# A change to a kernel

A Trainium2 kernel in Tile. Each change is traced through the code before it is run; then its result is given, and at the end why.

## The inputs

From the reference program:

~~~python
D_MODEL = 1024
BATCH = 1
SEQ = 256
DEPTH = 4
HEAD_DIM = 64
ROT_DIM = HEAD_DIM // 4
ROPE_THETA = 500000.0
N_MIXERS = 3
A_HEADS = D_MODEL // HEAD_DIM
A_KV_HEADS = 4
A_WINDOW = 128
WIN_BLK = 128
B_HEADS = D_MODEL // HEAD_DIM
B_GROUPS = ((128, 1), (512, 4), (2048, 16))
C_HEADS = D_MODEL // HEAD_DIM
MOBA_BLOCK = 256
MOBA_TOPK = 3
MOBA_QCHUNK = 16
D_FF = ((8 * D_MODEL + 3 * 256 - 1) // (3 * 256)) * 256
DN_ALPHA = (2 * DEPTH) ** 0.25
DN_BETA = (8 * DEPTH) ** -0.25
LN_EPS = 1e-5
NEG = -1e30
DEPTH_2 = 2
MEM_TOKENS = 256
N_BRANCH = 4
BRANCH_DIM = 512
CONV_DIM = 512
CONV_WIDTH = 3
DSA_HEADS = 8
DSA_HEAD_DIM = 64
IDX_HEADS = 8
IDX_DIM = 64
TOPK_MAX = 256
Q_BLOCK = 128
HG_HEADS = 4
HG_DK = 128
HG_DV = 128
HG_CHUNK = 64
MEM_HEADS = 4
MEM_HEAD_DIM = 128
ROT_DIM_2 = DSA_HEAD_DIM // 4
FFN_DIM = ((8 * D_MODEL // 3 + 255) // 256) * 256
EPS = 1e-6
IN_COLS = sum(SPLIT_SIZES)
_drawn_inputs = setup_inputs
def setup_inputs(seed=0):
    out = dict(first_inputs(seed))
    for name, value in second_inputs(seed + 1).items():
        if name != "x":
            out[name + "_2"] = value
    return out
def setup_inputs(seed=0):
    import zlib
    import numpy as np
    out = dict(_drawn_inputs(seed))
    spreads = {}
    factors = {'a_b_qkv': 2.876,
     'a_sinks': 5.562,
     'dsa_q_norm_2': 8.0,
     'dsa_k_norm_2': 8.0,
     'hgrn_lower_bounds_2': 4.111,
     'hgrn_out_norm_2': 5.581,
     'mem_norm_2': 8.0,
     'mem_q_norm_2': 8.0,
     'mem_k_norm_2': 8.0,
     'norm_ffn_2': 2.752}
    for name, (base, spread) in spreads.items():
        noise = np.random.default_rng([zlib.crc32(name.encode()), seed]).standard_normal(out[name].shape)
        drawn = base * np.exp(spread * noise) if base else spread * noise
        out[name] = __import__('jax').numpy.asarray(drawn.astype(out[name].dtype))
    for name, factor in factors.items():
        out[name] = (out[name] * factor).astype(out[name].dtype)
    return out
~~~

## The kernel

This version passes the check below. Parts that the changes do not touch are left out, as marked.

~~~python
import heapq
from contextlib import ExitStack
import numpy as np
import concourse.bass as bass
import concourse.tile as tile
from concourse import bacc, bass_utils, mybir
F32 = mybir.dt.float32
F32R = mybir.dt.float32r
I32 = mybir.dt.int32
AF = mybir.ActivationFunctionType
ALU = mybir.AluOpType
AX = mybir.AxisListType
P = 128
S = 256
D = 1024
NT = S // P
KT = D // P
HD = 64
DFF = 2816
DEPTH = 4
DEPTH_2 = 2
ALPHA = float((2 * DEPTH) ** 0.25)
LN_EPS = 1e-5
EPS = 1e-6
NEG = -1e30
RAW = 4
WSP = 8
SLACK = 150.0
PELAT = 200.0
SB = 217
PV = 135
LAGS = {"a": 4, "bc": 3, "out": 5, "ffn": 2, "end": 6, "in": 5, "out2": 3}
ENDCH = 4
HOT = "iq"
ORD = ("idx", "iq", "dq", "mq", "cx", "cc", "cb")
BC = 2
LOW = 0
LNS = ("bn", "bn")
AUTO = -200.0
OCT = 1
QUADS = 2
SCA = 600.0
SCN = 2
PTN = 2
MM = 3
XT = 8
PATIENCE = 3000.0
ONLY0 = False
STOCK = 4
SLOTS = 14
class Event:
    def __init__(self, flow):
        self.flow, self.time, self.waiters = flow, None, []
    def set(self, time=None):
        self.time = self.flow.cur if time is None else time
        for g in self.waiters:
            self.flow.at(self.time, g)
        self.waiters = []
class Buf:
    def __init__(self, slots, t):
        self.slots, self.t, self.also = slots, t, None
    def __getitem__(self, k):
        return self.t[k]
    def free(self, time=None):
        f = self.slots.flow
        f.at(f.cur if time is None else time, lambda: self.slots.release(self.t))
        if self.also:
            self.also.free(time)
class Slots:
    def __init__(self, flow, n, make, back=None):
        self.flow, self.n, self.make, self.back, self.waiters = flow, n, make, back, []
    def want(self, *args):
        return (self, args)
    def two(self, *args):
        return (self, (2, args))
    def take(self, args):
        if args and args[0] == 2:
            return [self.take(args[1]) for _ in range(2)] if self.n > 1 else None
        if self.n > 0:
            self.n -= 1
            return Buf(self, self.make(*args))
    def release(self, t):
        if self.back:
            self.back(t)
        self.n += 1
        while self.waiters:
            got = self.take(self.waiters[0][1])
            if got is None:
                break
            self.flow.resume(self.waiters.pop(0)[0], got)
class Flow:
    LAT = 250.0
    def __init__(self):
        self.now = self.cur = 0.0
        self.heap, self.asks, self.seq = [], [], 0
        self.busy = dict(act=0.0, dve=0.0, pool=0.0, dma=0.0)
        self.table = None
        self.idle = {"act": [], "dve": []}
        self.cold, self.spans = True, []
        self.urgent = self.stock = self.lag = 0
        self.soon, self.limit = False, 4
    def at(self, time, what):
        self.seq += 1
        heapq.heappush(self.heap, (time, self.seq, what))
    def spawn(self, gen):
        self.at(self.cur, gen)
    def resume(self, gen, value=None):
        try:
            while True:
# ... lines 110 to 130 left out
                else:
                    slots, args = got
                    if not slots.waiters:
                        value = slots.take(args)
                        if value is not None:
                            continue
                    slots.waiters.append((gen, args))
                return
        except StopIteration:
            pass
    def rank(self, ask):
        r = ask[0]
        if r == (5, 0) and self.lag > self.limit:
            r = (6, 0)
        elif r[0] == 5 and r[1] >= NT and self.soon:
            r = (4, r[1])
        return r, ask[1]
# ... lines 148 to 178 left out
    def op(self, eng, ns):
        end = max(self.busy[eng], self.cur) + ns
        self.busy[eng] = end
        return end + self.LAT
    def act(self, n, table=None):
        ns = n / 1.2 + 120
        if table is not None and table != self.table:
            self.table = table
            ns += 1300
        return self.op("act", ns)
    def dve(self, n):
        return self.op("dve", n / 0.96 + 75)
    def pool(self, n):
        return self.op("pool", n * 2.1 + 120)
    def pe(self, ns):
        while self.spans and self.spans[0][1] < self.now - 3413:
            self.spans.pop(0)
        share = sum(b - max(a, self.now - 3413) for a, b in self.spans) / 3413
        self.cold = share < 0.97 if self.cold else share < 0.35
        if self.cold:
            ns *= 2
        if self.spans and self.spans[-1][1] == self.now:
            self.spans[-1][1] += ns
        else:
            self.spans.append([self.now, self.now + ns])
        self.now += ns
        self.cur = self.now
        return self.now + PELAT
class Parts:
    def __init__(self, h, l, evs=(), levs=()):
        self.h, self.l, self.evs, self.levs = h, l, evs, levs
    def free(self):
        self.h.free()
        self.l.free()
class Piece:
    def __init__(self, flow, srcs):
        self.srcs, self.hready, self.ready, self.users = srcs, Event(flow), Event(flow), NT
        self.buf = None
    def used(self, t):
        f = self.ready.flow
        if self.users == NT:
            f.stock -= 1
        if t < NT:
            f.lag += 1 - 2 * t
        self.users -= 1
        if self.users == 0:
            self.buf.free()
class Net:
    def __init__(self, nc, tc, ctx, t_in, out):
# ... lines 228 to 230 left out
        pool = lambda name, bufs=1, **kw: ctx.enter_context(tc.tile_pool(name=name, bufs=bufs, **kw))
        self.const = pool("const")
        sb, ps = pool("work"), pool("psum", space=bass.MemoryType.PSUM)
        def slots(tag, n, p=sb):
            return Slots(f, n, lambda shape, dt=F32: p.tile(shape, dt, tag=tag, name=self.nm(tag), bufs=n))
        self.raw = slots("raw", RAW)
        wh, wl = slots("wh", WSP), slots("wl", WSP)
        self.wsp = Slots(f, WSP, lambda shape: (wh.make(shape, F32R), wl.make(shape, F32R)))
        self.xs = slots("x", 4)
        self.xT = slots("xT", XT)
        self.bc = slots("bc", BC)
        self.s = slots("s", SLOTS)
        self.sc = self.pieces("sc", SCN)
        self.pT = self.pieces("pT", PTN)
        self.mm = slots("mm", MM, ps)
        self.acc = slots("acc", 8 - MM, ps)
        self.sm = pool("small", 4)
        self.lead = Slots(f, MM - 1, lambda: None)
        self.turns = Slots(f, 2, lambda _: None)
        self.octets = Slots(f, OCT, lambda _: None)
        self.quads = Slots(f, QUADS, lambda _: None)
        self.plan, self.groups, self.rows = [], {}, {}
    def pieces(self, tag, n):
        buf = self.const.tile([P, n * 1560], F32, name=tag)
        def cut(w):
            left = [buf[:, k * w:(k + 1) * w] for k in range(n * 1560 // w)]
            return Slots(self.f, len(left), lambda: left.pop(0), left.append)
        return {w: cut(w) for w in (520, 1560)}
    def room(self, slots, n):
        return slots[520 if n <= 256 else 1560].want()
    def halves(self, sc, n):
        w = 260 if n <= 256 else 780
        return [sc[:, z * w:(z + 1) * w] for z in range(2)]
    def nm(self, s):
        self.n += 1
        return f"{s}_{self.n}"
    def small(self, shape, tag):
        return self.sm.tile(shape, F32, tag=tag, name=self.nm(tag))
    def event(self):
        return Event(self.f)
    def group(self, key, w, *ranges, rows=256):
        g = [Piece(self.f, [w[k:k + rows, a:b].rearrange("(k p) c -> p k c", p=P) for a, b in ranges])
             for k in range(0, w.shape[0], rows)]
        assert key not in self.groups
        self.groups[key] = g
        self.plan += g
    def loader(self):
        nc = self.nc
        for piece in self.plan:
            shape = [P, piece.srcs[0].shape[1], sum(s.shape[2] for s in piece.srcs)]
            raw = yield self.raw.want(shape)
            at = 0
            for src in piece.srcs:
                nc.sync.dma_start(raw[:, :, at:at + src.shape[2]], src)
                at += src.shape[2]
            self.f.spawn(self.split(piece, raw, shape, self.f.op("dma", shape[1] * shape[2] * 1.45) + 1800))
    def split(self, piece, raw, shape, arrival):
        nc, f = self.nc, self.f
        yield arrival
        piece.buf = yield self.wsp.want(shape)
        h, l = piece.buf.t
        yield "act", 1
        nc.scalar.copy(h[:], raw[:])
        end = f.act(shape[1] * shape[2])
        piece.hready.set(end)
        yield end
        yield "dve", 1
        nc.vector.tensor_sub(l[:], raw[:], h[:])
        end = f.dve(shape[1] * shape[2])
        raw.free(end)
        piece.ready.set(end)
        f.stock += 1
    def dense(self, t, xt, key, ps):
        nc, f = self.nc, self.f
        n, pieces = ps.shape[-1], self.groups[key]
        last = 2 * len(pieces) - 1
        left, todo = [3] * len(pieces), [3] * (last + 1)
        waiting, there = [], lambda ev: ev is None or ev.time is not None and ev.time <= f.cur
        count = 0
        def product(a, b, j, k):
            nonlocal count
            count += 1
            nc.tensor.matmul(ps, a[:, k, :], b[:, k % 2, :], start=count == 1, stop=count == 3 * (last + 1))
            f.pe(max(n, 384) / 2.4 + 2.5)
            todo[k] -= 1
            if todo[2 * j] == todo[2 * j + 1] == 0:
                pieces[j].used(t)
        def flush():
            for w in [w for w in waiting if there(w[0])]:
                waiting.remove(w)
                product(*w[1:])
        for j, piece in enumerate(pieces):
            yield piece.hready
            h, l = piece.buf.t
            for k in (2 * j, 2 * j + 1):
                part = lambda evs: evs[k * len(evs) // (last + 1)] if evs else None
                if xt.evs:
                    yield part(xt.evs)
                if len(waiting) > 7:
                    yield waiting[0][0]
                yield "pe", (5, t)
                flush()
                product(xt.h, h, j, k)
                waiting += [(piece.ready, xt.h, l, j, k), (part(xt.levs), xt.l, h, j, k)]
                flush()
        while waiting:
# ... lines 337 to 340 left out
    def phase(self, t, name):
        if t == 0:
            self.f.limit = LAGS[name]
    def proj(self, t, xt, key, n=512):
        lead = None if t == NT - 1 else (yield self.lead.want())
        ps = yield self.mm.want([P, 512])
        ps.also = lead
        end = yield from self.dense(t, xt, key, ps[:, :n])
        return ps, end
    def turn(self, blocks, rank):
        nc = self.nc
        ps = yield self.acc.want([P, 512])
        yield "pe", rank
        for j, b in enumerate(blocks):
            nc.tensor.transpose(ps[:, j * P:(j + 1) * P], b, self.ident[:])
        yield self.f.pe(112 * len(blocks))
        return ps
    def turned(self, blocks, dst, rank):
        n = len(blocks)
        ps = yield from self.turn(blocks, rank)
        p3 = ps[:, :n * P].rearrange("p (j t) -> p j t", j=n)
        busy = self.f.busy
        if max(busy["act"], self.f.cur) < max(busy["dve"], self.f.cur) + AUTO:
            self.nc.scalar.copy(dst, p3)
            end = self.f.act(n * P)
        else:
            self.nc.vector.tensor_copy(dst, p3)
            end = self.f.dve(n * P)
        ps.free(end)
        yield end
    def parts(self, h, l, blocks, rank, hev=None, lev=None):
        n = len(blocks)
        ps = yield from self.turn(blocks, rank)
# ... lines 374 to 385 left out
    def hurry(self, n, t):
        if not ONLY0 or t == 0:
            self.f.urgent += n
    def pair(self, n):
        h = yield self.xT.want([P, KT, P], F32R)
        l = yield self.xT.want([P, KT, P], F32R)
        return Parts(h, l, *([self.event() for _ in range(n)] for _ in range(2)))
    def parts_x(self, x, rank, hurried=False, late=0.0, then=None):
        xt = yield from self.pair(2)
        self.f.spawn(self.parts_2(xt, x, rank, hurried, late, then))
        return xt
    def parts_2(self, xt, x, rank, hurried, late, then):
        for g in range(2):
            yield late * g
            k = slice(4 * g, 4 * g + 4)
            yield from self.parts(xt.h[:, k, :], xt.l[:, k, :],
                                  [x[:, (4 * g + j) * P:(4 * g + j + 1) * P] for j in range(4)], rank,
                                  xt.evs[g], xt.levs[g])
        if hurried:
            self.hurry(-1, rank[1])
        if then:
            then()
    def add_row(self, key, row, n=D):
        self.rows[key] = [self.event(), row, n]
    def load_rows(self):
        for r in self.rows.values():
            b = yield self.bc.want([P, D])
            self.nc.sync.dma_start(b[:, :r[2]], r[1].partition_broadcast(P))
            r.append(b)
            r[0].set(self.f.op("dma", 1500.0) + 2000)
    def row(self, *key):
        r = self.rows[key]
        yield r[0]
        return r[3]
    def setup(self):
# ... lines 421 to 438 left out
        V = nc.vector
# ... lines 440 to 476 left out
    def rotate(self, q, nh, tab):
        eng = self.nc.vector
        a = self.sm.tile([P, 8, 16], F32, tag="ra", name=self.nm("ra"), bufs=2)
        b = self.sm.tile([P, 8, 16], F32, tag="rb", name=self.nm("rb"), bufs=2)
        a, b = a[:, :nh, :], b[:, :nh, :]
        c = tab[:, 0].rearrange("p a e -> p (a e)")[:, None, :].to_broadcast([P, nh, 16])
        eng.tensor_tensor(a, q[:, :, 0:16], c, op=ALU.mult)
        eng.tensor_tensor(b[:, :, 0:8], q[:, :, 8:16], tab[:, 1, 0][:, None, :].to_broadcast([P, nh, 8]), op=ALU.mult)
        eng.tensor_tensor(b[:, :, 8:16], q[:, :, 0:8], tab[:, 1, 1][:, None, :].to_broadcast([P, nh, 8]), op=ALU.mult)
        eng.tensor_tensor(q[:, :, 0:16], a, b, op=ALU.add)
        self.f.dve(nh * 16)
        self.f.dve(nh * 8)
        self.f.dve(nh * 8)
        return self.f.dve(nh * 16) + 300
    def heads(self, t, two, l, m, left):
        nc, f = self.nc, self.f
        nb = len(two[0][2])
        n = nb * P
        sc = yield self.room(self.sc, n)
        scs = self.halves(sc, n)
        w = n
        if two[0][5] is not None:
            w = n + 1
            for head, s in zip(two, scs):
                nc.gpsimd.tensor_copy(s[:, n:w], head[5])
        at = 0
        ends = [0.0, 0.0]
        for j in range(len(two[0][1])):
            both = [head[1][j] for head in two]
            wb = len(both[0][0]) * P
            pss = yield self.acc.two([P, 512])
            yield "pe", (1, t)
            for b in range(len(both[0][0])):
                for head, (ks, _), ps in zip(two, both, pss):
                    g, k = ks[b]
                    nc.tensor.matmul(ps[:, b * P:(b + 1) * P], head[0][g], k, start=True, stop=True)
            yield f.pe(2 * SB * len(both[0][0]))
            for z, (head, (ks, mask), ps, s) in enumerate(zip(two, both, pss, scs)):
                mz = m[:, z:z + 1]
                src, dst = ps[:, :wb], s[:, at:at + wb]
                if len(mask.shape) == 3:
                    src, dst = (x.rearrange("p (g s) -> p g s", g=mask.shape[1]) for x in (src, dst))
                nc.vector.tensor_tensor_reduce(dst, src, mask, -0.125, head[4] if j == 0 else mz,
                                               ALU.add, ALU.min, accum_out=mz)
                ends[z] = f.dve(wb + 40)
                ps.free(ends[z])
            at += wb
        for z, s in enumerate(scs):
            yield ends[z]
            nc.scalar.activation(s[:, :w], s[:, :w], AF.Exp, scale=-1.0, bias=m[:, z:z + 1], accum_out=l[:, z:z + 1])
            end = f.act(n + 220, "exp")
        yield end
        pT = yield from self.shares(t, sc, n, l)
        yield "pe", (1, t)
        for b in range(nb):
            for z, head in enumerate(two):
                nc.tensor.matmul(head[3], head[2][b], pT[:, (z * nb + b) * P:(z * nb + b + 1) * P],
                                 start=b == 0, stop=b == nb - 1)
        f.pe(2 * PV * nb)
        pT.free(f.now)
        self.through(left)
    def shares(self, t, sc, n, l):
        nc, f = self.nc, self.f
        nb = n // P
        scs = self.halves(sc, n)
        nc.vector.reciprocal(l, l)
        first = f.dve(8)
        ends = []
        for z, s in enumerate(scs):
            if max(f.busy["act"], first) < f.busy["dve"] + SCA:
                nc.scalar.mul(s[:, :n], s[:, :n], l[:, z:z + 1])
                ends.append(f.act(n))
            else:
                nc.vector.tensor_scalar(s[:, :n], s[:, :n], l[:, z:z + 1], None, op0=ALU.mult)
                ends.append(f.dve(n))
        pT = yield self.room(self.pT, n)
        blocks = [(s[:, b * P:(b + 1) * P], end) for s, end in zip(scs, ends) for b in range(nb)]
        evs = []
        for g in range(0, 2 * nb, 4):
            some = blocks[g:g + 4]
            yield max(end for _, end in some)
            ev = self.event()
            evs.append(ev)
            f.spawn(self.then(self.turned([b for b, _ in some],
                                          pT[:, g * P:(g + len(some)) * P].rearrange("p (j t) -> p j t", t=P),
                                          (1, t)), ev))
        for ev in evs:
            yield ev
        sc.free()
        return pT
    def through(self, left):
        left[0] -= 1
        if left[0] == 0:
            left[1].set(self.f.now + 260)
    def by_two(self, t, heads, l, m, left):
        for h in range(0, len(heads), 2):
            self.f.spawn(self.heads(t, heads[h:h + 2], l[:, h:h + 2], m[:, h:h + 2], left))
    def weights_a(self, i, j):
        w = self.i["a_w_qkv"][j]
        self.group((i, "kv"), w, (D, D + 512))
        for c in range(2):
            self.group((i, "q", c), w, (c * 512, c * 512 + 512))
    def shared_a(self, i, j):
        sh = dict(kT=[None] * NT, v=[None] * NT, kv=[self.event() for _ in range(NT)], left=[NT])
        nc = self.nc
        sh.update(nsink=self.sinks[:, 1, j])
        return sh
    def mixer_a(self, i, j, t, xt, sh):
        nc, f = self.nc, self.f
        ps, end = yield from self.proj(t, xt, (i, "kv"))
        f.spawn(self.kv_a(t, i, ps, end, sh))
        qT = [None] * 2
        qe = [self.event() for _ in range(2)]
        for c in range(2):
            ps, end = yield from self.proj(t, xt, (i, "q", c))
# ... lines 592 to 603 left out
    def after_a(self, sh, evs):
        for ev in evs:
            yield ev
        sh["left"][0] -= 1
        if sh["left"][0] == 0:
            for z in sh["kT"] + sh["v"]:
                z.free()
# ... lines 611 to 633 left out
    def q_a(self, t, i, c, ps, end, sh, qT, ev):
# ... lines 635 to 640 left out
        ps.free(end)
        if t == NT - 1 and c == 1:
            b.free(end)
        yield self.roped
        yield self.rotate(q[:], 8, self.rope[1][t])
        qT[c] = yield self.s.want([P, 4, P])
        yield from self.turned([q[:, 2 * h:2 * h + 2, :].rearrange("p a d -> p (a d)") for h in range(4)],
                               qT[c][:], (1, t))
        q.free()
        ev.set()
    def octet_a(self, t, c, qT, sh, m, l, oT, done):
        nc, f = self.nc, self.f
        turn = yield self.octets.want(None)
        ops = yield self.acc.want([P, 512])
        left = [4, self.event()]
        ts = range(t + 1)
        heads = []
        for hh in range(8):
            h = 8 * c + hh
            r = slice((hh % 2) * HD, (hh % 2) * HD + HD)
            g = h // 4
            heads.append(([qT[c][r, hh // 2, :]],
                          [([(0, sh["kT"][u][r, g, :]) for u in ts], self.masks[:, 0, (1 - t) * P:])],
                          [sh["v"][u][:, g, :] for u in ts], ops[r, (hh // 2) * P:(hh // 2 + 1) * P],
                          sh["nsink"][:, h:h + 1], sh["nsink"][:, h:h + 1]))
        self.by_two(t, heads, l[:, 8 * c:8 * c + 8], m[:, 8 * c:8 * c + 8], left)
        yield left[1]
        turn.free()
        qT[c].free()
        yield from self.finish_heads(ops, 4, oT, 4 * c, done, oT.levs[c])
    def finish_heads(self, ops, nb, oT, k0, hev, lev):
        nc, f = self.nc, self.f
        p3 = ops[:, :nb * P].rearrange("p (j t) -> p j t", j=nb)
        h, l = oT.h[:, k0:k0 + nb, :], oT.l[:, k0:k0 + nb, :]
        nc.scalar.copy(h, p3)
        end = f.act(nb * P)
        if hev:
            hev.set(end)
        yield end
        nc.vector.tensor_sub(l, p3, h)
        end = f.dve(nb * P)
        ops.free(end)
        lev.set(end)
    def weights_bc(self, i, w, ng):
        for qd in range(4):
            for g in range(ng):
                if qd % 2 == 0:
                    c0 = (3 * g + 2) * D + qd * 256
                    self.group((i, "v", qd, g), w, (c0, c0 + 512))
                self.group((i, "qk", qd, g), w, *[((3 * g + z) * D + qd * 256, (3 * g + z) * D + (qd + 1) * 256)
                                                  for z in range(2)])
    def shared_bc(self, ng):
        e = lambda: [[self.event() for _ in range(NT)] for _ in range(4)]
        return dict(v={}, qk={}, ready=e(), count=[[0] * NT for _ in range(4)], heads=[0] * 4)
    def mixer_bc(self, i, mask_ids, t, xt, sh):
        nc, f = self.nc, self.f
        ng = len(mask_ids)
        tab = self.rope[1][t]
        oT = yield from self.pair(4)
# ... lines 700 to 710 left out
    def arrived(self, t, qd, sh):
        sh["count"][qd][t] -= 1
        if sh["count"][qd][t] == 0:
            sh["ready"][qd][t].set()
    def v_bc(self, t, qd, g, ps, end, sh):
        nc, f = self.nc, self.f
        yield end
        v = yield self.s.want([P, 8, HD])
        nc.scalar.copy(v[:].rearrange("p h d -> p (h d)"), ps[:])
        end = f.act(512)
        ps.free(end)
        yield end
        sh["v"][qd // 2, g, t] = v
        self.arrived(t, qd, sh)
# ... lines 725 to 738 left out
    def quad(self, t, qd, mask_ids, sh, oT):
        nc, f = self.nc, self.f
        ng = len(mask_ids)
        for u in range(t + 1):
            yield sh["ready"][qd][u]
            if qd % 2:
                yield sh["ready"][qd - 1][u]
        if qd:
            yield oT.evs[qd - 1]
        m = self.small([P, 4], "m4")
        l = self.small([P, 4], "l4")
        turn = yield self.quads.want(None)
        ops = yield self.acc.want([P, 512])
        left = [2, self.event()]
        ts = range(t + 1)
        if t == 0:
            split = [range(ng)]
        else:
            split = [range(g, min(g + 2, ng)) for g in range(0, ng, 2)]
        heads = []
        for hh in range(4):
            r = slice((hh % 2) * HD, (hh % 2) * HD + HD)
            banks = []
            for gs in split:
                a, b = mask_ids[gs[0]], mask_ids[gs[-1]] + 1
                mask = self.masks[:, a:b, P:] if t == 0 else self.masks[:, a:b, :].rearrange("p g s -> p (g s)")
                if t == 0 and ng == 1:
                    mask = self.masks[:, a, P:]
                banks.append(([(g, sh["qk"][qd, g, u][r, 2 + hh // 2, :]) for g in gs for u in ts], mask))
            heads.append(([sh["qk"][qd, g, t][r, hh // 2, :] for g in range(ng)], banks,
                          [sh["v"][qd // 2, g, u][:, 4 * (qd % 2) + hh, :] for g in range(ng) for u in ts],
                          ops[r, (hh // 2) * P:(hh // 2 + 1) * P], -NEG, None))
        self.by_two(t, heads, l[:], m[:], left)
        yield left[1]
        turn.free()
        sh["heads"][qd] += 1
        if sh["heads"][qd] == NT:
            for g in range(ng):
                for u in range(NT):
                    sh["qk"][qd, g, u].free()
                    if qd % 2:
                        sh["v"][qd // 2, g, u].free()
        yield from self.finish_heads(ops, 2, oT, 2 * qd, oT.evs[qd], oT.levs[qd])
    def stats(self, kind):
        return kind, self.small([P, 2, 6], "bst") if kind == "bn" else self.small([P, 4], "sums")
    def square(self, out, src, acc, bias=0.0):
        self.nc.scalar.activation(out, src, AF.Square, scale=1.0 / 32, bias=bias, accum_out=acc)
        return self.f.act(out.shape[-1] + 220)
    def norm(self, t, r, old, gb, st):
# ... lines 788 to 797 left out
        else:
# ... lines 799 to 803 left out
            old.free(end)
        halves = [slice(0, 512), slice(512, 1024)]
        def center():
            for hs in halves:
                if t:
                    yield "dve", 0
                nc.vector.scalar_tensor_tensor(r[:, hs], r[:, hs], mv[:, 0:1], g[:, hs],
                                               op0=ALU.subtract, op1=ALU.mult)
                f.dve(580)
# ... lines 813 to 818 left out
        yield pw
        for hs in halves:
            if t:
                yield "dve", 0
# ... lines 823 to 827 left out
        kind, acc = st or ("", None)
# ... lines 829 to 864 left out
    def gains(self, i, which):
        g = yield from self.row(i, "g", which)
        b = yield from self.row(i, "b", which)
        return g, b
    def done_gains(self, t, gb):
        if t == NT - 1:
            for z in gb:
                z.free(self.f.busy["dve"])
    def then(self, gen, ev):
        ev.set((yield from gen))
    def weights_ffn(self, i, wu, wd):
        up = lambda ch: self.group((i, "g", ch), wu, (ch * 512, ch * 512 + 512)) or \
            self.group((i, "u", ch), wu, (DFF + ch * 512, DFF + ch * 512 + 512))
        down = lambda ch: self.group((i, "d", ch), wd[ch * 512:min(ch * 512 + 512, DFF), :], (0, D), rows=P)
        up(0)
        for ch in range(1, 5):
            up(ch)
            down(ch - 1)
        self.group((i, "g", 5), wu, (5 * 512, DFF), (DFF + 5 * 512, 2 * DFF))
        down(4)
        down(5)
# ... lines 886 to 888 left out
        acc = []
# ... lines 890 to 907 left out
    def silu(self, t, n, g, end, ev, keep=False):
        nc, f = self.nc, self.f
        yield end
        b = yield self.s.want([P, 512])
        nc.scalar.activation(b[:, :n], g[:, :n], AF.Silu)
        end = f.act(n, "silu")
        if not keep:
            g.free(end)
        ev.append(b)
        ev[0].set(end)
# ... lines 918 to 933 left out
    def down(self, t, i, ch, hid, acc):
# ... lines 935 to 942 left out
        ends = []
# ... lines 944 to 960 left out
        return acc, ends
    def add_norm(self, t, i, acc, ends, sh):
        f = self.f
        r = yield self.xs.want([P, D])
# ... lines 965 to 1039 left out
    def prescale(self, t, i, xt):
        bo = yield from self.row(i, "bo")
        yield xt.evs[1]
        yield "dve", 2
        x = self.x[t]
        self.nc.vector.scalar_tensor_tensor(x[:], x[:], ALPHA, bo[:], op0=ALU.mult, op1=ALU.add)
        end = self.f.dve(1100)
        if t == NT - 1:
            bo.free(end)
# ... lines 1049 to 1054 left out
        self.seg1, self.ends = (self.masks[:, k:k + 2, :].rearrange("p a s -> p (a s)") for k in (2, 4))
# ... lines 1056 to 1071 left out
    def starter(self, t, end):
        yield end
        self.f.spawn(self.tokens(t))
    def setup2(self):
        nc, f = self.nc, self.f
        self.causal = self.const.tile([P, P], I32, name="causal")
        nc.sync.dma_start(self.causal[:], self.i["c_causal"])
        c = lambda shape, name: self.const.tile(shape, F32, name=name)
# ... lines 1080 to 1087 left out
        ps = yield self.acc.want([P, 512])
# ... lines 1089 to 1109 left out
        self.at = c([P, 4, P], "at")
# ... lines 1111 to 1131 left out
    def weights_lift(self, li, n):
        for c in range(2):
            g0 = 5320 + n * D + c * 512
            self.group((("h", li), "gate", n, c), self.i["w_in_2"][li], (g0, g0 + 512))
            self.group((("h", li), "lift", n, c), self.i["w_lift_2"][li, n], (c * 512, c * 512 + 512))
    def root(self, ss, n):
        self.nc.gpsimd.tensor_tensor(ss, ss, self.mhalf[:, :n], op=ALU.pow)
        return self.f.pool(60 + n)
    def rms_rows(self, x, st, g, y=None):
# ... lines 1141 to 1161 left out
        return y
    def rms_heads(self, out, ps, nh, hd, g):
        nc, f = self.nc, self.f
        ps3 = ps.rearrange("p (h d) -> p h d", d=hd)
# ... lines 1166 to 1179 left out
    def early(self, li):
        if li >= DEPTH_2:
            return
        e = lambda: [self.event() for _ in range(NT)]
        sh = self.sh["h", li] = dict(mk=[None] * NT, mkr=e(), mv=[None] * NT, mvr=e())
        sh["gmk"] = self.const.tile([P, P], F32, tag="gmk", name=self.nm("gmk"), bufs=2)
        self.nc.sync.dma_start(sh["gmk"][:], self.i["mem_k_norm_2"][li].partition_broadcast(P))
        mt, ready = [None] * NT, e()
        self.f.soon = False
        for u in range(NT):
            self.f.spawn(self.memory(u, li, sh, mt, ready[u]))
        self.f.spawn(self.memory_kv(li, sh, mt, ready))
    def shared_hybrid(self, li):
        nc = self.nc
        sh = self.sh["h", li]
        e = lambda: [self.event() for _ in range(NT)]
        sh.update(kk=[None] * NT, idx=e(), sel=[None] * NT, selr=e(), u=[None] * NT, ur=e(),
                  state=e(), hg=e(), y={(n, t): self.event() for n in range(4) for t in range(NT)}, yt={},
                  lifted={(n, t): self.event() for n in range(4) for t in range(NT)}, left=dict(kk=NT, mem=NT))
        gains = self.const.tile([P, 384], F32, tag="gains", name=self.nm("gains"))
        sh["gq"], sh["gk"], sh["gmq"], sh["go"] = (
            gains[:, a:b] for a, b in ((0, 64), (64, 128), (128, 256), (256, 384)))
        for k, nme in (("gq", "dsa_q_norm"), ("gk", "dsa_k_norm"), ("gmq", "mem_q_norm"), ("go", "hgrn_out_norm")):
            nc.sync.dma_start(sh[k], self.i[nme + "_2"][li].partition_broadcast(P))
# ... lines 1204 to 1263 left out
        acc, ends = yield from self.ffn(t, key, ft)
# ... lines 1265 to 1304 left out
    def select(self, t, ps, end, sh):
# ... lines 1306 to 1322 left out
        for h in range(0, 8, 2):
# ... lines 1324 to 1327 left out
            for u in range(t + 1):
                for z in range(2):
                    r = slice(z * HD, z * HD + HD)
                    nc.tensor.matmul(pss[z][:, u * P:(u + 1) * P], iq[r, h // 2, :], sh["kk"][u][1][r, :],
                                     start=True, stop=True)
            end = f.pe(2 * SB * (t + 1))
            for z in range(2):
                f.spawn(self.score(t, h + z, n, pss[z], end, rels[z], sum_, iw, rel if z else None))
        iq.free()
        yield f.now + 2500
        nc.vector.tensor_add(score, sum_, self.masks[:, 1, (1 - t) * P:])
        f.dve(n)
        cur = score
        for _ in range(8):
# ... lines 1342 to 1352 left out
        sh["selr"][t].set()
    def score(self, t, h, n, ps, end, rel, sum_, iw, piece):
        nc, f = self.nc, self.f
        yield end
# ... lines 1357 to 1364 left out
        end = f.dve(n + 66)
        if piece:
            piece.free(end)
    def sparse(self, t, ps, end, sh):
        nc, f = self.nc, self.f
# ... lines 1370 to 1376 left out
        q.free()
        for u in range(t + 1):
            yield sh["idx"][u]
        yield sh["selr"][t]
        sel, b = sh["sel"][t]
        m = self.small([P, 8], "dm")
        l = self.small([P, 8], "dl")
        turn = yield self.turns.want(None)
        ops = yield self.acc.want([P, 512])
        left = [4, self.event()]
        ts = range(t + 1)
        heads = []
        for h in range(8):
            r = slice((h % 2) * HD, (h % 2) * HD + HD)
            heads.append(([qT[r, h // 2, :]], [([(0, sh["kk"][u][0][r, :]) for u in ts], sel)],
                          [sh["kk"][u][2] for u in ts], ops[r, (h // 2) * P:(h // 2 + 1) * P], -NEG, None))
        self.by_two(t, heads, l[:], m[:], left)
        yield left[1]
        turn.free()
        qT.free()
        b.free()
        sh["left"]["kk"] -= 1
        if sh["left"]["kk"] == 0:
            for u in range(NT):
                sh["kk"][u][4].free()
        yield from self.branch(t, 1, ops, sh)
    ORDER = (3, 0, 1, 2)
    def y_tile(self, t, n, sh):
        k = self.ORDER.index(n)
        if k >= 2:
            yield sh["lifted"][self.ORDER[k - 2], t]
        y = yield self.xT.want([P, KT, P], F32R)
        sh["yt"][n, t] = y
        return Parts(y[:, 0:4, :], y[:, 4:8, :])
    def branch(self, t, n, ops, sh):
        oT = yield from self.y_tile(t, n, sh)
        yield from self.finish_heads(ops, 4, oT, 0, None, sh["y"][n, t])
    def lift(self, t, li, n, ht, merged, sh, new=False):
        nc, f = self.nc, self.f
        for c in range(2):
            cs = slice(c * 512, (c + 1) * 512)
            ps, end = yield from self.proj(t, ht, (("h", li), "gate", n, c))
            ev = [self.event()]
            f.spawn(self.gate(ps, end, ev))
            yield sh["y"][n, t]
# ... lines 1422 to 1426 left out
    def gate(self, ps, end, ev):
        nc, f = self.nc, self.f
        yield end
        g = yield self.s.want([P, 512])
        nc.scalar.activation(g[:], ps[:], AF.Sigmoid)
        end = f.act(512, "sigmoid")
        ps.free(end)
        ev.append(g)
        ev[0].set(end)
    def merge(self, ps, end, ev, merged, cs, new):
# ... lines 1437 to 1439 left out
        g = ev[1]
        dst = merged[:, cs] if new else g[:]
        nc.vector.tensor_mul(dst, g[:], ps[:])
        end = f.dve(512)
        ps.free(end)
        if not new:
            yield end
            nc.gpsimd.tensor_tensor(merged[:, cs], merged[:, cs], g[:], op=ALU.add)
# ... lines 1448 to 1464 left out
    def memory_kv(self, li, sh, mt, ready):
        for ev in ready:
            yield ev
        for c in range(2):
            for u in range(NT):
                yield self.groups[("h", li), "mem", c][0].ready
                ps, end = yield from self.proj(NT + u, mt[u], (("h", li), "mem", c))
                self.f.spawn((self.memory_k, self.memory_v)[c](u, ps, end, sh))
                if c == 1:
                    mt[u].free()
    def memory_k(self, u, ps, end, sh):
        yield end
        k = yield self.s.want([P, 4, P])
        yield from self.rms_heads(k[:], ps[:], 4, P, sh["gmk"][:])
        ps.free()
        mk = yield self.s.want([P, 4, P])
        yield from self.turned([k[:, h, :] for h in range(4)], mk[:], (3, u))
        k.free()
        sh["mk"][u] = mk
        sh["mkr"][u].set()
    def memory_v(self, u, ps, end, sh):
        yield end
        v = yield self.s.want([P, 4, P])
        self.nc.scalar.copy(v[:].rearrange("p h d -> p (h d)"), ps[:])
        end = self.f.act(512)
        ps.free(end)
        sh["mv"][u] = v
        sh["mvr"][u].set(end)
    def recall(self, t, ps, end, sh):
# ... lines 1494 to 1507 left out
        ops = yield self.acc.want([P, 512])
        left = [2, self.event()]
        for h in range(0, 4, 2):
            f.spawn(self.recall_two(t, h, qT, sh, ops, l[:, h:h + 2], m[:, h:h + 2], left))
# ... lines 1512 to 1519 left out
    def recall_two(self, t, h0, qT, sh, ops, l, m, left):
        nc, f = self.nc, self.f
        scale = float(P ** -0.5)
        rank = (1, t)
        sc = yield self.room(self.sc, S)
        ps = yield self.acc.want([P, 512])
        yield "pe", rank
        for z in range(2):
            for u in range(NT):
                nc.tensor.matmul(ps[:, (NT * z + u) * P:(NT * z + u + 1) * P], qT[:, h0 + z, :],
                                 sh["mk"][u][:, h0 + z, :], start=True, stop=True)
        yield f.pe(2 * SB * NT)
        nc.vector.tensor_reduce(m, ps[:].rearrange("p (z s) -> p z s", z=2), AX.X, ALU.max)
        f.dve(2 * S)
        nc.vector.tensor_scalar(m, m, -scale, None, op0=ALU.mult)
        yield f.dve(1)
        for z, s in enumerate(self.halves(sc, S)):
            nc.scalar.activation(s[:, :S], ps[:, z * S:(z + 1) * S], AF.Exp, scale=scale, bias=m[:, z:z + 1],
                                 accum_out=l[:, z:z + 1])
            end = f.act(S + 220, "exp")
        ps.free(end)
        yield end
        pT = yield from self.shares(t, sc, S, l)
        yield "pe", rank
        for z in range(2):
            h = h0 + z
            for b in range(NT):
                nc.tensor.matmul(ops[:, h * P:(h + 1) * P], sh["mv"][b][:, h, :],
                                 pT[:, (NT * z + b) * P:(NT * z + b + 1) * P], start=b == 0, stop=b == NT - 1)
        pT.free(f.pe(2 * SB * NT))
        self.through(left)
    def conv_u(self, t, ps, end, hold):
        nc, f = self.nc, self.f
        yield end
        a = yield self.s.want([P, 512])
        nc.scalar.copy(a[:], ps[:])
        end = f.act(512)
        ps.free(end)
        hold.append(a)
        hold[0].set(end)
# ... lines 1560 to 1598 left out
        ps = yield from self.turn([a[:, b * P:(b + 1) * P] for b in range(4)], (1, t))
# ... lines 1600 to 1616 left out
    def after(self, ev, buf):
        yield ev
        buf.free()
# ... lines 1620 to 1634 left out
        for src, dst in zip(sg, (f3, kT[:])):
# ... lines 1636 to 1655 left out
    def hg_i(self, t, li, ps, end, ev, sh):
        nc, f = self.nc, self.f
        yield end
        v = yield self.s.want([P, 4, P])
        nc.scalar.copy(v[:].rearrange("p h d -> p (h d)"), ps[:])
        end = f.act(512)
        ps.free(end)
        ev.append(v)
        ev[0].set(end)
    def hg_g(self, t, li, ps, end, ev, sh):
        nc, f = self.nc, self.f
        yield end
        g = yield self.s.want([P, 4, P])
        nc.scalar.activation(g[:].rearrange("p h d -> p (h d)"), ps[:], AF.Silu)
        end = f.act(512, "silu")
        ps.free(end)
        yield end
        nc.gpsimd.tensor_tensor(g[:], g[:], sh["go"][:, None, :].to_broadcast([P, 4, P]), op=ALU.mult)
        ev.append(g)
        ev[0].set(f.pool(512))
    def hgrn(self, t, li, ev, sh):
        nc, f = self.nc, self.f
        V = nc.vector
        def mul(o, a, b, n=256):
            V.tensor_tensor(o, a, b, op=ALU.mult)
            f.dve(n)
        yield ev["f"][0]
        _, fT, kT = ev["f"]
# ... lines 1684 to 1714 left out
        one = lambda z, half: z[:, :, half, 31:32].to_broadcast([P, 8, 32])
# ... lines 1716 to 1720 left out
        ks = inv[:].rearrange("p (h t) -> p h t", h=4)
        ps = yield self.acc.want([P, 512])
# ... lines 1723 to 1738 left out
        at = self.at
# ... lines 1740 to 1803 left out
    def run(self):
        self.weights()
        self.sh, self.st, self.finished = {}, [None] * NT, 0
        f = self.f
        f.spawn(self.load_x())
        f.run()
        assert self.finished == NT
INV = np.array([
# ... lines 1812 to 1816 left out
def mask_table():
    q = np.arange(P)[:, None] + P
    k = np.arange(S)[None, :]
    d = q - k
    ok = [(d >= 0) & (d <= 127), d >= 0, (d >= 0) & (d <= 128),
          (d >= 0) & (d % 4 == 0), (d >= 0) & (d % 16 == 0)]
    return np.where(np.stack(ok), 0.0, NEG).astype(np.float32)
def causal_blocks():
    s, t = np.arange(P)[:, None], np.arange(P)[None, :]
    return ((s // 64 == t // 64) & (t >= s)).astype(np.int32)
def kernel(**a):
# ... lines 1828 to 1833 left out
    t_in = {k: nc.dram_tensor(k, list(v.shape), mybir.dt.from_np(v.dtype), kind="ExternalInput").ap()
            for k, v in arrays.items()}
    out = nc.dram_tensor("out", [1, S, D], F32, kind="ExternalOutput").ap()
# ... lines 1837 to 1842 left out
~~~

## The check

Each version is built for the chip and then run in the instruction-level simulator with its race detector on. The run must end, and the outputs must be finite and agree with the reference within bounds. A version can fail by a data race, a semaphore race, a deadlock, NaN or inf, wrong values, a read of memory that it has not written, or a refusal by the build. The simulator fills memory that was never written with NaN and refuses most reads of bytes that still belong to an earlier tile. Tile gives a tile its slot at its first write; tiles of one tag take their slots in the order in which the code first writes them, while other ready work may be reordered; a deadlock over slots is found when the kernel is built.

## Change 1, to the kernel above

~~~diff
--- before.py
+++ after.py
@@ -37,7 +37,7 @@
 LOW = 0
 LNS = ("bn", "bn")
 AUTO = -200.0
-OCT = 1
+OCT = 2
 QUADS = 2
 SCA = 600.0
 SCN = 2
@@ -261,6 +261,10 @@
     def halves(self, sc, n):
         w = 260 if n <= 256 else 780
         return [sc[:, z * w:(z + 1) * w] for z in range(2)]
+    def several(self, slots, n, k):
+        if k == 2 or n <= P:
+            return [(yield self.room(slots, n))]
+        return (yield slots[520].two())
     def nm(self, s):
         self.n += 1
         return f"{s}_{self.n}"
@@ -488,57 +492,65 @@
         self.f.dve(nh * 8)
         self.f.dve(nh * 8)
         return self.f.dve(nh * 16) + 300
-    def heads(self, t, two, l, m, left):
-        nc, f = self.nc, self.f
-        nb = len(two[0][2])
+    def heads(self, t, some, l, m, left):
+        nc, f = self.nc, self.f
+        nh, nb = len(some), len(some[0][2])
         n = nb * P
-        sc = yield self.room(self.sc, n)
-        scs = self.halves(sc, n)
+        sc = yield from self.several(self.sc, n, nh)
+        if nh == 4 and nb == 1:
+            scs = [sc[0][:, z * 130:(z + 1) * 130] for z in range(nh)]
+        else:
+            scs = [x for piece in sc for x in self.halves(piece, n)]
         w = n
-        if two[0][5] is not None:
+        if some[0][5] is not None:
             w = n + 1
-            for head, s in zip(two, scs):
+            for head, s in zip(some, scs):
                 nc.gpsimd.tensor_copy(s[:, n:w], head[5])
         at = 0
-        ends = [0.0, 0.0]
-        for j in range(len(two[0][1])):
-            both = [head[1][j] for head in two]
-            wb = len(both[0][0]) * P
-            pss = yield self.acc.two([P, 512])
+        ends = [0.0] * nh
+        for j in range(len(some[0][1])):
+            of_all = [head[1][j] for head in some]
+            wb = len(of_all[0][0]) * P
+            banks = yield self.acc.two([P, 512])
+            pss = [banks[z % 2][:, z // 2 * wb:(z // 2 + 1) * wb] for z in range(nh)]
             yield "pe", (1, t)
-            for b in range(len(both[0][0])):
-                for head, (ks, _), ps in zip(two, both, pss):
-                    g, k = ks[b]
-                    nc.tensor.matmul(ps[:, b * P:(b + 1) * P], head[0][g], k, start=True, stop=True)
-            yield f.pe(2 * SB * len(both[0][0]))
-            for z, (head, (ks, mask), ps, s) in enumerate(zip(two, both, pss, scs)):
+            for z in range(0, nh, 2):
+                for b in range(len(of_all[0][0])):
+                    for head, (ks, _), ps in list(zip(some, of_all, pss))[z:z + 2]:
+                        g, k = ks[b]
+                        nc.tensor.matmul(ps[:, b * P:(b + 1) * P], head[0][g], k, start=True, stop=True)
+            yield f.pe(nh * SB * len(of_all[0][0]))
+            for z, (head, (ks, mask), ps, s) in enumerate(zip(some, of_all, pss, scs)):
                 mz = m[:, z:z + 1]
-                src, dst = ps[:, :wb], s[:, at:at + wb]
+                src, dst = ps, s[:, at:at + wb]
                 if len(mask.shape) == 3:
                     src, dst = (x.rearrange("p (g s) -> p g s", g=mask.shape[1]) for x in (src, dst))
                 nc.vector.tensor_tensor_reduce(dst, src, mask, -0.125, head[4] if j == 0 else mz,
                                                ALU.add, ALU.min, accum_out=mz)
                 ends[z] = f.dve(wb + 40)
-                ps.free(ends[z])
+                if z >= nh - 2:
+                    banks[z % 2].free(ends[z])
             at += wb
         for z, s in enumerate(scs):
             yield ends[z]
             nc.scalar.activation(s[:, :w], s[:, :w], AF.Exp, scale=-1.0, bias=m[:, z:z + 1], accum_out=l[:, z:z + 1])
             end = f.act(n + 220, "exp")
         yield end
-        pT = yield from self.shares(t, sc, n, l)
+        pTs = yield from self.shares(t, sc, scs, n, l)
         yield "pe", (1, t)
-        for b in range(nb):
-            for z, head in enumerate(two):
-                nc.tensor.matmul(head[3], head[2][b], pT[:, (z * nb + b) * P:(z * nb + b + 1) * P],
-                                 start=b == 0, stop=b == nb - 1)
-        f.pe(2 * PV * nb)
-        pT.free(f.now)
+        for z0 in range(0, nh, 2):
+            for b in range(nb):
+                for z in (z0, z0 + 1):
+                    head, q = some[z], z * nb + b
+                    pT = pTs[q // 4][:, q % 4 * P:(q % 4 + 1) * P] if len(pTs) > 1 else pTs[0][:, q * P:(q + 1) * P]
+                    nc.tensor.matmul(head[3], head[2][b], pT, start=b == 0, stop=b == nb - 1)
+        f.pe(nh * PV * nb)
+        for pT in pTs:
+            pT.free(f.now)
         self.through(left)
-    def shares(self, t, sc, n, l):
-        nc, f = self.nc, self.f
-        nb = n // P
-        scs = self.halves(sc, n)
+    def shares(self, t, sc, scs, n, l):
+        nc, f = self.nc, self.f
+        nb, nh = n // P, len(scs)
         nc.vector.reciprocal(l, l)
         first = f.dve(8)
         ends = []
@@ -549,28 +561,33 @@
             else:
                 nc.vector.tensor_scalar(s[:, :n], s[:, :n], l[:, z:z + 1], None, op0=ALU.mult)
                 ends.append(f.dve(n))
-        pT = yield self.room(self.pT, n)
+        pTs = yield from self.several(self.pT, n, nh)
         blocks = [(s[:, b * P:(b + 1) * P], end) for s, end in zip(scs, ends) for b in range(nb)]
         evs = []
-        for g in range(0, 2 * nb, 4):
+        for g in range(0, nh * nb, 4):
             some = blocks[g:g + 4]
             yield max(end for _, end in some)
             ev = self.event()
             evs.append(ev)
+            pT, at = (pTs[g // 4], 0) if len(pTs) > 1 else (pTs[0], g)
             f.spawn(self.then(self.turned([b for b, _ in some],
-                                          pT[:, g * P:(g + len(some)) * P].rearrange("p (j t) -> p j t", t=P),
+                                          pT[:, at * P:(at + len(some)) * P].rearrange("p (j t) -> p j t", t=P),
                                           (1, t)), ev))
         for ev in evs:
             yield ev
-        sc.free()
-        return pT
+        for z in sc:
+            z.free()
+        return pTs
     def through(self, left):
         left[0] -= 1
         if left[0] == 0:
             left[1].set(self.f.now + 260)
-    def by_two(self, t, heads, l, m, left):
-        for h in range(0, len(heads), 2):
-            self.f.spawn(self.heads(t, heads[h:h + 2], l[:, h:h + 2], m[:, h:h + 2], left))
+    def by_some(self, t, heads, l, m):
+        k = 4 if len(heads[0][2]) <= 2 else 2
+        left = [len(heads) // k, self.event()]
+        for h in range(0, len(heads), k):
+            self.f.spawn(self.heads(t, heads[h:h + k], l[:, h:h + k], m[:, h:h + k], left))
+        return left[1]
     def weights_a(self, i, j):
         w = self.i["a_w_qkv"][j]
         self.group((i, "kv"), w, (D, D + 512))
@@ -652,7 +669,6 @@
         nc, f = self.nc, self.f
         turn = yield self.octets.want(None)
         ops = yield self.acc.want([P, 512])
-        left = [4, self.event()]
         ts = range(t + 1)
         heads = []
         for hh in range(8):
@@ -663,8 +679,7 @@
                           [([(0, sh["kT"][u][r, g, :]) for u in ts], self.masks[:, 0, (1 - t) * P:])],
                           [sh["v"][u][:, g, :] for u in ts], ops[r, (hh // 2) * P:(hh // 2 + 1) * P],
                           sh["nsink"][:, h:h + 1], sh["nsink"][:, h:h + 1]))
-        self.by_two(t, heads, l[:, 8 * c:8 * c + 8], m[:, 8 * c:8 * c + 8], left)
-        yield left[1]
+        yield self.by_some(t, heads, l[:, 8 * c:8 * c + 8], m[:, 8 * c:8 * c + 8])
         turn.free()
         qT[c].free()
         yield from self.finish_heads(ops, 4, oT, 4 * c, done, oT.levs[c])
@@ -749,7 +764,6 @@
         l = self.small([P, 4], "l4")
         turn = yield self.quads.want(None)
         ops = yield self.acc.want([P, 512])
-        left = [2, self.event()]
         ts = range(t + 1)
         if t == 0:
             split = [range(ng)]
@@ -768,8 +782,7 @@
             heads.append(([sh["qk"][qd, g, t][r, hh // 2, :] for g in range(ng)], banks,
                           [sh["v"][qd // 2, g, u][:, 4 * (qd % 2) + hh, :] for g in range(ng) for u in ts],
                           ops[r, (hh // 2) * P:(hh // 2 + 1) * P], -NEG, None))
-        self.by_two(t, heads, l[:], m[:], left)
-        yield left[1]
+        yield self.by_some(t, heads, l[:], m[:])
         turn.free()
         sh["heads"][qd] += 1
         if sh["heads"][qd] == NT:
@@ -1383,15 +1396,13 @@
         l = self.small([P, 8], "dl")
         turn = yield self.turns.want(None)
         ops = yield self.acc.want([P, 512])
-        left = [4, self.event()]
         ts = range(t + 1)
         heads = []
         for h in range(8):
             r = slice((h % 2) * HD, (h % 2) * HD + HD)
             heads.append(([qT[r, h // 2, :]], [([(0, sh["kk"][u][0][r, :]) for u in ts], sel)],
                           [sh["kk"][u][2] for u in ts], ops[r, (h // 2) * P:(h // 2 + 1) * P], -NEG, None))
-        self.by_two(t, heads, l[:], m[:], left)
-        yield left[1]
+        yield self.by_some(t, heads, l[:], m[:])
         turn.free()
         qT.free()
         b.free()
@@ -1539,7 +1550,7 @@
             end = f.act(S + 220, "exp")
         ps.free(end)
         yield end
-        pT = yield from self.shares(t, sc, S, l)
+        pT, = yield from self.shares(t, [sc], self.halves(sc, S), S, l)
         yield "pe", rank
         for z in range(2):
             h = h0 + z
~~~

### Trace

**1. Hunks in order.**
- `OCT` 1→2: two `octet_a` may hold an `acc` bank (`ops`) at once.
- `several`: new; returns one piece of `sc`/`pT`, or two 520-pieces via `two()`.
- `heads`: takes `nh` = 2 or 4 heads; new `sc` cuts, two score banks shared by column halves, reordered score and PV matmuls, bank free at `z >= nh - 2`.
- `shares`: takes `scs`, returns list `pTs`, frees a list.
- `by_some`: picks `k`, builds `left`.
- `octet_a`, `quad`, `sparse`: call `by_some`, local `left` removed.
- `recall_two`: new `shares` signature.

**2. `k` and `left`.** `k = 4 if len(heads[0][2]) <= 2 else 2`. `octet_a` and `sparse`: nb = t+1 ≤ 2, so k = 4, `left = [2]`, two spawns. `quad` with ng = 1: k = 4, `left = [1]`, one spawn. `quad` with ng = 3: nb = 3 or 6, k = 2, `left = [2]`. Each spawn calls `through` once, so the counts match. The removed `yield left[1]` is replaced by yielding the same event.

**3. `sc` cuts.** Each buffer is 2·1560 = 3120 columns: six 520-pieces or two 1560-pieces, over the same bytes as before.
- nh = 4, nb = 1: one piece; z·130 gives 0, 130, 260, 390..520; w ≤ 129 fits in 130.
- nh = 4, nb = 2: `two()` passes `(2, ())`, `take` returns two `Buf`; `halves(piece, 256)` gives four 260 ranges, w ≤ 257.
- nh = 2, n = 384 or 768: `k == 2`, one 1560 piece, halves of 780.

Is every byte written before Exp reads it? Columns 0..n come from `tensor_tensor_reduce`, column n from the gpsimd sink copy, SBUF to SBUF. Exp reads `s[:, :w]` only. Closed.

Can a 520-piece and a 1560-piece be live together? That needs n ≤ 256 and n > 256 in flight at once. ng = 3 uses 1560 for both t; the choice of width for each n is as in `room`, so no new mix arises.

**4. Score banks.** `pss[z] = banks[z % 2][:, z // 2 * wb : ...]`. For wb = 256: z=0 bank0 0:256, z=1 bank1 0:256, z=2 bank0 256:512, z=3 bank1 256:512. For wb = 128: 0:128 and 128:256. For nh = 2, z//2 = 0; wb is 384 (t=0), or 512 then 256 (t=1); `src = ps` equals the old `ps[:, :wb]`, and the rearrange with g = 3 sees 384 columns.

Row tiles: `r = slice((hh % 2) * HD, ...)`. The Trainium skill, PSUM — Partial Sum Buffer, states that different row tiles may not write one bank at the same time. Bank0 receives z = 0, 2 (operands on partitions 0–63), bank1 receives z = 1, 3 (64–127). Groups start at h = 0 or 4, so parity holds. One row tile per bank.

Flags: all score matmuls are `start=True, stop=True`. The same page states that `first_mm` clears bits, not data, so head 0's scores survive head 2's matmul. All matmuls precede the vector reads in code, and only the vector engine reads these banks. Both banks are freed after z = 2 and 3, their last readers; for nh = 2, after z = 0 and 1.

**5. `pT`.** nh = 4, nb = 1: one piece, one `turned` of 4 blocks, columns 0:512 ≤ 520; reads `pTs[0][:, q*P]` for q = 0..3. nh = 4, nb = 2: g = 0 → `pTs[0]`, g = 4 → `pTs[1]`. `blocks` runs z-major, index z·2+b = q; the read takes `pTs[q // 4]`, column q % 4. q = 5 (z=2, b=1) is piece 1, slot 1, written by g = 4, j = 1. nh = 2, nb = 6: one piece, `at = g` = 0, 4, 8, top column 1536 ≤ 1560. `recall_two`: nh = 2, one-element list, unpack succeeds. All `evs` are awaited before the PV matmuls are traced.

**6. PV accumulation into `ops`.** Order for nh = 4, nb = 2: z0 start, z1 start, z0 stop, z1 stop, then z2 start, z3 start, z2 stop, z3 stop. z0 and z2 share partitions 0–63 of one bank, at columns 0:128 and 128:256. Does z2's start clear bits of an open group? z0's group is complete at b = 1 before `z0 = 2` begins. z0 and z1 interleave on partitions 0–63 and 64–127, different quadrants, independent. No `yield` lies inside this loop, so the second spawn's heads cannot interleave. The Trainium skill, TensorE: Matmul & The Clock Gate, states that matmuls start and end in program order. All PV operands span 128 partitions, so no row-tile pair exists here.

**7. Slot waits on `sc`/`pT`.** Six 520-pieces. With `OCT = 2`, up to four octet spawns want 1 or 2 each; three pairs fit and the fourth waits holding only its octet's `ops`. `take` of two is all-or-nothing. A spawn holding `pT` needs an `acc` bank for `turned` and then nothing more. `sc` is freed only after `pT` is obtained, but `pT` holders never want `sc`, so these two pools form no cycle.

**8. `acc` banks, `8 - MM` = 5.** Long holders: octet `ops` now 2, `quads` 2, `turns` 2. With two octets live, 3 banks remain: one `acc.two` plus one `turn`. Score banks are released after vector work that needs no further slot, and the banks of `turned` after one copy. `release` serves the head waiter first; a `two` at the head blocks until 2 are free, which happens once the short holders finish, provided long holders number at most 3.

`octet_a` calls `turn.free()` before `finish_heads` frees `ops`, so a third and fourth octet could take `ops` while earlier ones drain. `finish_heads` needs no slot, so those banks return. Only NT·2 = 4 octets exist per layer, two unfinished at a time.

Can the FFN accumulators (`acc = []` in `ffn`) sit beside octets? Tile 0 in `ffn` has finished its own octets, leaving tile 1's two. If `down` holds two `acc` banks for its D = 1024 output, long holders reach 4, one bank is free and `acc.two` waits until tile 0's FFN frees them. That FFN consumes weight pieces with `users = NT`, from `WSP = 8` slots, which tile 1 cannot release while in attention; its own transposes would also queue behind the waiting `two`. The same count of 2 + 2 would arise from `QUADS = 2`, so the constants do not separate the cases. The bodies of `ffn`, `down`, `hidden` and `run` are left out, so this cannot be decided from the printed lines.

**9. Tile slots.** The flow's own counters keep live `acc` tiles at 5 or fewer, and each bank is first written after the previous holder's last reader is traced. `ops` is taken early but first written in the PV loop, so Tile's count of live tiles is no higher than the flow's. No new SBUF or PSUM space is added.

**10. Weighing.** Indices, widths, row-tile separation and accumulation order all close on printed lines. The riskiest new access is two heads sharing a score bank and the `ops` quadrant; it is closed by `banks[z % 2]` and by `for z0 in range(0, nh, 2)` outside the `b` loop. The remaining risk is a stall over `acc` with `OCT = 2`, possible but not shown by printed code. The forecast is a pass.

Verdict before the run: it passes the check (chance of passing: 80 in 100).

### Result

The version passed the check.

## Why change 1 passed

A near version failed with a data race:

~~~text
PsumBankConflict: PSUM bank conflict (core 0): PE WRITE(acc_91_454) and the earlier PE WRITE(acc_91_454) both use PSUM bank 4, partitions 0-31, and nothing orders them: the earlier instruction is PE instruction #159 and engine PE is only synchronized with PE instructions through #134. PSUM collision: two Tensor Engine matmuls from different row tiles (stationary operands at SBUF partitions 0 and 64, tiling mode 64x128) write the same PSUM bank quadrant (partitions 0-127 and 0-127) without ordering. The PE array runs different row tiles of one tiling mode concurrently; on trn2 this is NRT error 1004 (PSUM_COLLISION) at 4 or more fp32 columns per matmul and silently wrong sums at 1-2 columns.
[cut]
~~~

From that version to this one:

~~~diff
--- before.py
+++ after.py
@@ -512,10 +512,6 @@
             of_all = [head[1][j] for head in some]
             wb = len(of_all[0][0]) * P
-            per = 512 // wb if nh == 4 else 1
-            if nh // per == 1:
-                banks = [(yield self.acc.want([P, 512]))]
-            else:
-                banks = yield self.acc.two([P, 512])
-            pss = [banks[z // per][:, (z % per) * wb:(z % per + 1) * wb] for z in range(nh)]
+            banks = yield self.acc.two([P, 512])
+            pss = [banks[z % 2][:, z // 2 * wb:(z // 2 + 1) * wb] for z in range(nh)]
             yield "pe", (1, t)
             for z in range(0, nh, 2):
@@ -533,6 +529,6 @@
                                                ALU.add, ALU.min, accum_out=mz)
                 ends[z] = f.dve(wb + 40)
-                if z % per == per - 1:
-                    banks[z // per].free(ends[z])
+                if z >= nh - 2:
+                    banks[z % 2].free(ends[z])
             at += wb
         for z, s in enumerate(scs):
~~~

The riskiest place is the score matmuls, where four heads now share two PSUM banks. A head's operands start at partition `(hh % 2) * HD`, so even heads use the row tile at 0 and odd heads the one at 64. The Trainium skill, PSUM — Partial Sum Buffer, states that different row tiles must not write one bank at the same time. The message states the same rule.

`pss = [banks[z % 2][:, z // 2 * wb:(z // 2 + 1) * wb] ...]` keeps it: bank 0 takes z = 0, 2 and bank 1 takes z = 1, 3. Groups start at h = 0 or 4, so parity holds. The earlier kernel was protected by one bank per head from `self.acc.two`.

The near version used `banks[z // per]` with `per = 512 // wb`. For wb = 128, per = 4 and all four heads share one bank. For wb = 256, per = 2 and z = 0, 1 share bank 0. Either way, neighbouring matmuls from partitions 0 and 64 write one bank, which matches "stationary operands at SBUF partitions 0 and 64" on `acc_91_454`. The message does not name wb. By the message, the chip would raise error 1004; that was not run.

The trace in hindsight. Step 4 decided it: "One row tile per bank", the property the near version lost. 

Step 3's "no new mix arises" did not check whether 520 and 1560 pieces of neighbouring layers overlap in time; that depends on left-out lines. Step 8 rested on the left-out `ffn`, most of `down` and the scheduler loop behind `f.run()` (`Net.run` itself is printed, and the printed lines name no `hidden`); its two FFN banks were a guess, marked open. The pass settles that doubt: with `OCT = 2` this build does not stall over `acc`. It also shows no unordered access over `sc` or `pT` in the simulator. It settles nothing about the chip.

To carry over. When a change packs several matmul outputs into one PSUM bank, list the start partition of each matmul's operands per bank. Matmuls from different row tiles of one tiling mode must not write the same PSUM bank quadrant without a wait or an explicit drain between them; different banks avoid the pair.
